# A change to a kernel

A Trainium2 kernel in raw Bass. Each change is traced through the code before it is run; then its result is given, and at the end why.

## The inputs

From the reference program:

~~~python
D_MODEL = 1024
BATCH = 1
SEQ = 512
DEPTH = 1
HEAD_DIM = 128
N_HEADS = D_MODEL // HEAD_DIM
GDN_HEADS = N_HEADS // 2
NSA_HEADS = N_HEADS - GDN_HEADS
GDN_WIDTH = GDN_HEADS * HEAD_DIM
NSA_WIDTH = NSA_HEADS * HEAD_DIM
GDN_CONV = 4
GDN_CHUNK = 64
CMP_BLOCK = 32
CMP_STRIDE = 16
SEL_BLOCK = 64
N_SELECT = 16
WINDOW = 512
Q_BLOCK = 128
D_FF = 2816
FFN_CONV = 3
N_GATES = 3
IN_SPLITS = (GDN_WIDTH, GDN_WIDTH, GDN_WIDTH, GDN_WIDTH, GDN_HEADS, GDN_HEADS,
             NSA_WIDTH, HEAD_DIM, HEAD_DIM, HEAD_DIM, HEAD_DIM, HEAD_DIM, HEAD_DIM,
             N_GATES * NSA_HEADS)
N_IN = 4 * GDN_WIDTH + 2 * GDN_HEADS + NSA_WIDTH + 6 * HEAD_DIM + N_GATES * NSA_HEADS
EPS = 1e-6
NEG_INF = -1e30
FORCE_BONUS = 1e4
POOL_WIDTH = D_MODEL // 2
POOL_GROUPS = 4
POOL_GROUP_WIDTH = POOL_WIDTH // POOL_GROUPS
POOL_WINDOWS = (2, 4, 8, 16)
CONV_WIDTH = D_MODEL // 2
CONV_KERNEL = 31
N_BRANCHES = 2
IN_WIDTH = POOL_WIDTH + 2 * CONV_WIDTH + N_BRANCHES * D_MODEL
def setup_inputs(seed=0):
    out = dict(first_inputs(seed))
    for name, value in second_inputs(seed + 1).items():
        if name != "x":
            out[name + "_2"] = value
    return out
def setup_inputs(seed=0):
    import zlib
    import numpy as np
    out = dict(_drawn_inputs(seed))
    spreads = {}
    factors = {'norm1_w': 8.0,
     'gdn_out_norm_w': 8.0,
     'nsa_q_norm_w': 8.0,
     'nsa_k_norm_cmp': 45.268,
     'nsa_k_norm_slc': 21.926,
     'nsa_k_norm_win': 8.0,
     'cmp_k_pos': 45.818,
     'cmp_k_w1': 2.761,
     'cmp_k_w2': 2.863,
     'cmp_v_pos': 64.0,
     'norm2_w': 7.225,
     'ffn_conv_b': 7.922,
     'ada_b_2': 5.859,
     'norm1_g_2': 5.164,
     'b_in_2': 64.0,
     'pool_scale_2': 20.548,
     'dw_bias_2': 64.0,
     'conv_ln_g_2': 58.104,
     'conv_ln_b_2': 200.0,
     'norm2_g_2': 32.64}
    for name, (base, spread) in spreads.items():
        noise = np.random.default_rng([zlib.crc32(name.encode()), seed]).standard_normal(out[name].shape)
        drawn = base * np.exp(spread * noise) if base else spread * noise
        out[name] = __import__('jax').numpy.asarray(drawn.astype(out[name].dtype))
    for name, factor in factors.items():
        out[name] = (out[name] * factor).astype(out[name].dtype)
    return out
~~~

## The kernel

This version passes the check below. Parts that the changes do not touch are left out, as marked.

~~~python
import numpy as np
import concourse.bass as bass
from concourse import mybir
from contextlib import ExitStack
F32 = mybir.dt.float32
U32 = mybir.dt.uint32
ALU = mybir.AluOpType
ACT = mybir.ActivationFunctionType
X = mybir.AxisListType.X
P = 128
S = 512
D = 1024
KT = D // P
NC = S // P
# ... lines 15 to 19 left out
NCMP = (S - 32) // 16 + 1
CMP_L, CMP_STRIDE = 32, 16
FF = 2816
FT = FF // P
SLOTS = 4
WIDE = FF // 2
LEVELS = 7
MANY = 14
NROW = 2 * HD + 2 * NH + 3 * NH
TAPS = 31
PW = (2, 4, 8, 16)
HEADS, TOPK, NKEYS = 8, 16, 128
RING = 9
BATCH = 2
# ... lines 34 to 38 left out
def _cols(widths):
    out, at = {}, 0
    for name, w in widths:
        out[name] = (at, at + w)
# ... lines 43 to 50 stand in the diff
    ("kn_cmp", 1), ("kn_slc", 1), ("kn_win", 1), ("pos_k", CMP_L), ("pos_v", CMP_L), ("fconv", 2 * FT * 3),
    ("fbias", 2 * FT), ("b_in", 28), ("pscale", 4), ("dw", 4 * TAPS), ("dwb", 4), ("lng", 4), ("lnb", 4)])
# ... lines 53 to 58 stand in the diff
    FIRST[_n] = _at
    _at += _b
SLOTS2 = 3
# ... lines 62 to 64 left out
CHUNK = 8
# ... lines 66 to 80 left out
SIDE = [p for p in [*range(1, 53), *range(82, 105)] if p % 3]
# ... lines 82 to 87 left out
for _c, _p in enumerate((104, 2 * TILE + 4, 3 * TILE + 4, 3 * TILE + 30)):
# ... lines 89 to 125 left out
def build(nc, a, out):
    ctx = ExitStack()
    with ctx:
# ... lines 129 to 132 left out
        hT = h_all[:, 0:KT * S].rearrange("p (k n) -> p k n", n=S)
        ring = sb("ring", [P, SLOTS, WIDE])
        const = sb("const", [P, NCONST])
        param = sb("param", [P, NPARAM])
# ... lines 137 to 139 left out
        mod = sb("mod", [P, 2, 48])
        eff = sb("eff", [P, 4, KT])
        silc = sb("silc", [P, 2, KT])
# ... lines 143 to 145 left out
        def area(at, *dims):
            n = int(np.prod(dims))
            assert at + n <= AR, (at, n)
            v = arena[:, at:at + n]
            names = "abcde"[:len(dims)]
            if len(dims) == 1:
                return v
            return v.rearrange("p (" + " ".join(names) + ") -> p " + " ".join(names),
                               **dict(zip(names[1:], dims[1:])))
        def cst(name):
            return const[:, CONST[name][0]:CONST[name][1]]
        def par(name, i=0, n=1):
            b = PARAM[name][0] + i
            return param[:, b:b + n]
        def mat(name):
            return mats[:, MATS[name][0]:MATS[name][1]]
# ... lines 162 to 167 stand in the diff
        kswn = area(11264, 2, S)
        vrow = area(12288, NC, 2, HD)
        roww = area(13312, KT, NROW)
        cv = area(15520, 2, S)
# ... lines 172 to 198 left out
        kcp = area(0, 2, CMP_L, NCMP)
        hid = area(19008, 2, NCMP)
# ... lines 201 to 274 left out
        PS = ctx.enter_context(nc.psum_tensor("PS", [P, 8, S], F32))
# ... lines 276 to 292 left out
        blocks_done = sem("blocks_done")
        ada_used = sem("ada_used")
# ... lines 295 to 318 left out
        h_ready = sem("h_ready")
# ... lines 320 to 333 left out
        inputs_loaded = sem("inputs_loaded")
        rest_loaded = sem("rest_loaded")
        rows_loaded = sem("rows_loaded")
# ... lines 337 to 349 left out
        modcol_done = sem("modcol_done")
        negm_ready = sem("negm_ready")
        normed = sem("normed")
# ... lines 353 to 357 left out
        params_loaded = sem("params_loaded")
# ... lines 359 to 371 left out
        qkv_ready = sem("qkv_ready")
# ... lines 373 to 385 left out
        silu_c_ready = sem("silu_c_ready")
# ... lines 387 to 398 left out
        vec_step = sem("vec_step")
# ... lines 400 to 410 left out
        zq_ready = sem("zq_ready")
        slot_ready = [sem(f"slot{j}_ready") for j in range(SLOTS)]
# ... lines 413 to 418 stand in the diff
                return sg_ready, 28 * half + m + 1
            if name == "branch":
# ... lines 421 to 429 left out
            return 2 + TURN[name, half, m] % SLOTS2
        block = ctx.enter_context(nc.Block())
# ... lines 432 to 444 stand in the diff
                with sp.Fori(lo, blocks // SLOTS) as i:
                    for j in range(SLOTS):
                        sp.wait_ge(blocks_done, FIRST[name] + i * SLOTS + j - SLOTS + 1)
                        if name == "down":
                            src = a[name][bass.ds(i * 2 + j // 2, 1)].rearrange("o p n -> p (o n)")[:, (j % 2) * WIDE:(j % 2 + 1) * WIDE]
                        else:
                            src = a[name][bass.ds(i * SLOTS + j, 1)].rearrange("o p n -> p (o n)")
                        sp.dma_start(ring[:, j, :width], src).then_inc(slot_ready[j], 16)
            for t, (name, half, m) in enumerate(ORDER):
                if (name, half, m) == ("query", 1, KT):
                    sp.wait_ge(fin_ready, 1)
                    sp.dma_start(out[0], prow).then_inc(out_done, 16)
                if t < SLOTS2:
                    sp.wait_ge(blocks_done, FIRST["down"] + 13 + t)
                else:
                    sp.wait_ge(half_done, t - SLOTS2 + 1)
                if name == "down":
                    c, k = divmod(m, KT)
                    lo, hi = c * CHUNK * P, min(FT, (c + 1) * CHUNK) * P
                    sp.dma_start(w2[:, t % SLOTS2, 0:hi - lo], a[name][k][:, lo:hi]).then_inc(slot_ready[t % SLOTS2], 16)
                else:
                    sp.dma_start(w2[:, t % SLOTS2, :], a[name][m]).then_inc(slot_ready[t % SLOTS2], 16)
            for c in range(1, NC - 1):
                sp.wait_ge(fin_ready, c + 1)
                sp.dma_start(out[c], prow).then_inc(out_done, 16)
            for v in range(2):
                sp.wait_ge(fin_ready, NC + 1 + v)
                sp.dma_start(out[NC - 1][:, v * S:(v + 1) * S], prow[:, v * S:(v + 1) * S]).then_inc(out_done, 16)
            sp.wait_ge(out_done, 16 * (NC + 1))
        @block.tensor
        def _(pe):
            def mm(o, l, r, start=True, stop=True):
                return nc.tensor.matmul(o, l, r, start=start, stop=stop)
            def tiles(j, n=KT):
                return [ring[:, j, k * P:(k + 1) * P] for k in range(n)]
            def gemm(name, rhs, freed, base, first=0, last=None, h=None, n=S):
                last = dict((n, b) for n, b, _ in STREAM)[name] if last is None else last
                with pe.Fori(first // SLOTS, last // SLOTS) as i:
                    for j in range(SLOTS):
                        pe.wait_ge(slot_ready[j], 16 * (FIRST[name] // SLOTS) + 16 + i * 16)
                        pe.wait_ge(freed, base + i * SLOTS + j - 3)
                        for k, w in enumerate(tiles(j)):
                            if j == 0 and h is not None:
                                pe.wait_ge(h_ready, KT * h + k + 1)
                            ins = mm(PS[:, j, :n], w, rhs[:, k, :], k == 0, k == KT - 1)
                        ins.then_inc(blocks_done, 1)
            def norm(n, w=S):
                if n:
                    pe.wait_ge(sq_used, SUMS[n] + KT)
                    mm(PS[:, 7, :w], ones, ssum[:, :w]).then_inc(sq_used, 1)
                    return
                for k in range(KT):
                    pe.wait_ge(sq_ready, KT * n + k + 1)
                    mm(PS[:, 7, :w], ones, sq[:, k % 2, :w], k == 0, k == KT - 1).then_inc(sq_used, 1)
            def columns(src, blk, g):
# ... lines 500 to 517 stand in the diff
                mm(PS[0:MANY, b, :], cst("strip")[:, MANY - 1 - row:2 * MANY - 1 - row], sq[:, t % 2, :], t == first, t == final
                   ).then_inc(hm_used, 1)
            def spread(i, row, src, b, freed):
                pe.wait_ge(hm_normed, freed)
                mm(PS[:, b, :], ident[0:MANY, row:row + 1].to_broadcast([MANY, P]), src).then_inc(hm_bc, 1)
            def gate_sums():
                pe.wait_ge(g_ready, 1)
                mm(PS[:, 4, 0:16], cst("upper"), gsm[:, 5, :])
                mm(PS[:, 4, 16:32], ones, gsm[:, 5, :]).then_inc(gc_done, 1)
            def decay(h):
# ... lines 528 to 535 left out
                mm(PS[:, 2, :], ones, Ug[:, h, :, :].rearrange("p c n -> p (c n)"))
                mm(PS[:, 3, :], ones, Ib[:, h, :, :].rearrange("p c n -> p (c n)"))
# ... lines 538 to 544 left out
            def turn(i):
                if i == 0:
                    pe.wait_ge(mod_ready, 2)
                elif i == 1:
# ... lines 549 to 551 left out
                for c in range(NC):
                    t = slice(c * P, (c + 1) * P)
                    ins = nc.tensor.transpose(PS[:, 6 + i % 2, t], qkv[:, 8 + i if i < 4 else i, t], ident)
                ins.then_inc(tr_ready, 1)
            pe.wait_ge(row_evac, 2 * NC)
            for m in range(24):
                j = m % SLOTS
                b = j if m < 12 else m % 2
                pe.wait_ge(slot_ready[j], 16 * (m // SLOTS + 1))
                if m >= 14:
                    pe.wait_ge(zq_ready, m - 13)
                elif m >= 4:
                    pe.wait_ge(conv_ready, m - 3)
# ... lines 565 to 578 stand in the diff
                    many_sum(m - 2, 0, 7, 7)
                if 11 <= m < 19:
                    i = m - 11
                    if i == 0:
                        pe.wait_ge(hm_recip, 1)
                    spread(i, i // 2 + 4 * (i % 2), rs[0:MANY, 0, :], 7, i)
                if m in (13, 15, 17, 19):
                    decay((m - 13) // 2)
                if m >= 19:
                    for i in ((0,), (1, 2), (3, 4), (5, 6), (7,))[m - 19]:
                        turn(i)
            pe.wait_ge(zq_ready, 12)
            for h in range(NH):
                pe.wait_ge(am_ready, h + 1)
                for c in range(NC):
                    ins = nc.tensor.transpose(PS[:, h, c * P:(c + 1) * P], Am[:, h, c, :], ident)
# ... lines 595 to 601 left out
            def second(i, h, final=False):
                pe.wait_ge(y_ready, i * NH + h + 1)
                pe.wait_ge(tt_ready, i * NH + h + 3)
                if not final:
# ... lines 606 to 621 left out
            pe.wait_ge(tt_ready, NH * LEVELS)
# ... lines 623 to 638 left out
            def compress(z):
                for b in range(4):
                    j = b
                    pe.wait_ge(slot_ready[j], 16 * (FIRST["cmp"] // SLOTS + z + 1))
# ... lines 643 to 645 left out
                    ins.then_inc(blocks_done, 1)
# ... lines 647 to 676 left out
            for h in range(NH):
                many_sum(MANY + h, MANY, MANY + 3, 5)
# ... lines 679 to 683 left out
            for h in range(NH):
                spread(MANY + h, 8 + h, rs[0:MANY, 0, :], 6 + h % 2, 13 + h)
            compress(1)
            for z in range(2):
                pe.wait_ge(hid_ready, z + 1)
# ... lines 689 to 695 stand in the diff
            mm(PS[:, 4, :NCMP], ones, sq[:, 0, :NCMP]).then_inc(hs_used, 1)
            pe.wait_ge(hs_normed, 1)
            pe.wait_ge(vc_ready, 1)
            def scores(n):
# ... lines 700 to 708 left out
                mm(PS[:, 4, :NCMP], q, kct[:, :NCMP]).then_inc(sc_done, 1)
            scores(0)
            scores(1)
            for n in range(NC * NH):
# ... lines 713 to 718 left out
                for k in range(c + 1):
                    nc.tensor.transpose(PS[:, 6, k * P:(k + 1) * P], Pm[:, n % 2, 0, k * P:(k + 1) * P], ident)
                for k in range(c + 1):
                    nc.tensor.transpose(PS[:, 7, k * P:(k + 1) * P], Pm[:, n % 2, 1, k * P:(k + 1) * P], ident)
                nc.tensor.transpose(PS[:NCMP, 5, P:2 * P], Pc[:, n % 2, :NCMP], ident
# ... lines 724 to 732 left out
                mm(o, vcr[:NCMP, :], PT[:NCMP, n % 2, 8, :], False, True).then_inc(av_done, 1)
# ... lines 734 to 740 left out
            for m in range(KT):
                if m == 1:
                    pe.wait_ge(ada_2_used, 4 * SLOTS)
# ... lines 744 to 747 left out
                for u in range(2):
                    q = 2 * m + u
                    pe.wait_ge(slot_ready[q % SLOTS], 16 * ((FIRST["down"] + q) // SLOTS + 1))
# ... lines 751 to 753 left out
                    ins.then_inc(blocks_done, 1)
            norm(2, HF)
            pe.wait_ge(ada_2_used, 8 * SLOTS)
# ... lines 757 to 759 left out
            def weights(name, s, m):
                t = TURN[name, s, m]
                pe.wait_ge(slot_ready[t % SLOTS2], 16 * (FIRST["down"] // SLOTS + 4 + t // SLOTS2 + 1))
# ... lines 763 to 765 left out
            def expand(m):
                w = weights("up", 1, m)
                if m == 0:
                    pe.wait_ge(h_ready, KT * 3)
# ... lines 770 to 780 left out
            def project(s, m):
                for k, w in enumerate(weights("w_in_2", s, m)):
                    if s == 0 and m == 0:
                        pe.wait_ge(h_ready, KT * 3 + k + 1)
# ... lines 785 to 850 left out
            def row_pair(p, start, stop):
# ... lines 852 to 857 left out
                rows = range(1 if p in SIDE else BATCH)
# ... lines 859 to 872 left out
            def broadcast_row(i):
                pe.wait_ge(hr_ready, 4)
                pe.wait_ge(brow_ready, i)
                for k in range(4):
                    n_ = 4 * (i % 2) + k
                    col = mod[:, 1, 40 + n_:41 + n_] if i < 2 else par("final", n_)
# ... lines 879 to 895 left out
            pe.wait_ge(ada_2_used, 12 * SLOTS)
# ... lines 897 to 904 left out
            mm(PS[:, 5, :HF], ones, ssum3).then_inc(sq3_used, 1)
# ... lines 906 to 918 left out
            def beside(p):
# ... lines 920 to 950 left out
                for m, at in enumerate(WOUT_AT):
# ... lines 952 to 975 left out
        def _(act):
            n = Count()
            A = nc.scalar.activation
            act.wait_ge(params_loaded, 16)
            A(silc[:, 0, :], par("c", 0, KT), ACT.Silu).then_inc(silu_c_ready, 1)
# ... lines 981 to 986 stand in the diff
                    if KT * z + k >= 2:
                        act.wait_ge(sq_used, SUMS[z] + k - 1)
                    if final is not None:
                        act.wait_ge(final, base + k + 1)
                    A(sq[:, k % 2, :w], xT[:, k, :w], ACT.Square).then_inc(sq_ready, 1)
                    act.wait_ge(sq_ready, n(sq_ready))
# ... lines 993 to 1002 stand in the diff
            act.wait_ge(inputs_loaded, 32)
            norm(0, 0, lambda k: mod[:, 0, k:k + 1])
            for c in range(NC):
                act.wait_ge(rows_done, c + 1)
                A(vrow[:, c, :, :].rearrange("p z d -> p (z d)"), PS[:, c, :2 * HD], ACT.Copy).then_inc(row_evac, 1)
                act.wait_ge(row_evac, n(row_evac))
                A(small[:, c, :], PS[:, c, 2 * HD:NROW], ACT.Copy).then_inc(row_evac, 1)
# ... lines 1010 to 1014 left out
            A(gsm[:, 3, :], gsm[:, 2, :], ACT.Ln, bias=one).then_inc(gate_ln, 1)
            A(gsm[:, 4, :], par("a_log", 0, 16), ACT.Exp).then_inc(gate_ea, 1)
            def square_many(t, src):
                if t >= 2:
                    act.wait_ge(hm_used, t - 1)
                A(sq[:, t % 2, :], src, ACT.Square).then_inc(hm_ready, 1)
# ... lines 1021 to 1027 stand in the diff
                if m < 8:
                    square_many(m, qkv[:, m, :])
                if m == 5:
                    act.wait_ge(e3_in, 1)
                    A(e3, g3, ACT.Exp).then_inc(e3_ready, 1)
                if m == 9:
                    root_many(8, rs[0:MANY, 0, :], 7)
            def decay(h):
                act.wait_ge(prep_ps, h + 1)
                act.wait_ge(dec_in, h + 1)
                A(eg, PS[:, 2, :], ACT.Exp).then_inc(eg_ready, 1)
                act.wait_ge(eg_ready, n(eg_ready))
# ... lines 1040 to 1045 stand in the diff
                act.wait_ge(zq_ready, n(zq_ready))
                if m in (13, 15, 17, 19):
                    decay((m - 13) // 2)
            square_many(8, mix[:, 4, :])
            square_many(9, mix[:, 5, :])
            def keep_y(i, h):
                act.wait_ge(y_done, i * NH + h + 1)
                A(Y[:, h, :, :].rearrange("p c n -> p (c n)"), PS[:, h % 2, :], ACT.Copy).then_inc(y_ready, 1)
                act.wait_ge(y_ready, n(y_ready))
            with act.Fori(0, LEVELS - 2) as i:
# ... lines 1056 to 1058 left out
                n.leave(LEVELS - 2)
            for h in range(NH):
                keep_y(LEVELS - 2, h)
            for h in range(NH):
                act.wait_ge(uw_done, h + 1)
                A(Um[:, h, :, :].rearrange("p c n -> p (c n)"), PS[:, 2 * (h % 2), :], ACT.Copy).then_inc(u_ready, 1)
                act.wait_ge(u_ready, n(u_ready))
            for c in range(NC):
# ... lines 1067 to 1069 left out
                if c == 2:
                    root_many(MANY, rsB[0:MANY, :], 5)
                act.wait_ge(o_done, c + 1)
                A(oT[:, :, c * P:(c + 1) * P], PS[:, 1 + c % 2, :].rearrange("p (h n) -> p h n", h=NH), ACT.Copy).then_inc(o_ready, 1)
                act.wait_ge(o_ready, n(o_ready))
            for h in range(NH):
                square_many(MANY + h, oT[:, h, :])
            root_many(MANY + NH, rs[0:MANY, 0, :], 5)
            for z in range(2):
                act.wait_ge(blocks_done, FIRST["cmp"] + 4 * (z + 1))
                A(hidT[:NCMP, z, :], PS[:NCMP, z, :P], ACT.Silu).then_inc(hid_ready, 1)
                act.wait_ge(hid_ready, n(hid_ready))
            act.wait_ge(hid_turned, 1)
            for z in range(2):
                A(hid[:, z, :], PS[:, 2 + z, :NCMP], ACT.Copy).then_inc(hid_ready, 1)
            act.wait_ge(kc_done, 1)
            A(kct[:, :NCMP], PS[:, 0, :NCMP], ACT.Copy).then_inc(kc_ready, 1)
            act.wait_ge(kc_ready, n(kc_ready))
            A(vcr[:NCMP, :], PS[:NCMP, 1, :HD], ACT.Copy).then_inc(vc_ready, 1)
            act.wait_ge(hm_used, MANY + NH)
            A(sq[:, 0, :NCMP], kct[:, :NCMP], ACT.Square).then_inc(hs_ready, 1)
            act.wait_ge(hs_used, 1)
            A(rs[:, 1, :NCMP], PS[:, 4, :NCMP], ACT.Sqrt, bias=eps, scale=1.0 / HD).then_inc(hs_std, 1)
            def exps(t):
# ... lines 1094 to 1097 left out
                A(Pm[:, t % 2, 0, :N], PS[:, 2 * (t % 2), :N], ACT.Exp, bias=m[:, 4:5], scale=SCALE, accum_out=m[:, 7:8]).then_inc(p_ready, 1)
                A(Pm[:, t % 2, 1, :N], PS[:, 2 * (t % 2) + 1, :N], ACT.Exp, bias=m[:, 5:6], scale=SCALE, accum_out=m[:, 8:9]).then_inc(p_ready, 1)
                act.wait_ge(sc_sub, t + 1)
                A(Pc[:, t % 2, :NCMP], sc[:, t % 2, :NCMP], ACT.Exp, scale=SCALE, accum_out=m[:, 6:7]).then_inc(p_ready, 1)
            exps(0)
            exps(1)
            for t in range(NC * NH):
# ... lines 1105 to 1109 left out
                A(PT[:, t % 2, 0:c + 1, :], PS[:, 6, :N].rearrange("p (k q) -> p k q", q=P), ACT.Copy).then_inc(pt_act, 1)
                A(PT[:NCMP, t % 2, 8, :], PS[:NCMP, 5, P:2 * P], ACT.Copy).then_inc(pt_act, 1)
                act.wait_ge(av_done, t + 1)
                A(mix[:, 4 + h, c * P:(c + 1) * P], PS[:, 5, 2 * P:3 * P], ACT.Copy).then_inc(att_ready, 1)
# ... lines 1114 to 1124 left out
            def keep_block(s, m):
                act.wait_ge(half_done, TURN["w_in_2", s, m] + 1)
                src = PS[:, bank("w_in_2", s, m), :HF]
                t = (m - 4) // 2
                if m < 4:
# ... lines 1130 to 1132 left out
                    A(pT[m % 2][:, 16:], src, ACT.Identity, bias=par("b_in", m)).then_inc(sg_ready, 1)
# ... lines 1134 to 1178 left out
            def apply3(s):
                shift, col = (0, 2) if s == 1 else (24, 3)
# ... lines 1181 to 1197 left out
            def keep_rows(c, half, b):
                act.wait_ge(hr_done, 2 * c + half + 1)
                act.wait_ge(hr_ready, 2 * c + half)
                if c > 1:
                    act.wait_ge(dots_ready, TOPK * HEADS * (c - 1))
                    act.wait_ge(fin_sq, c - 1)
                A(hrow[:, c % 2, half * S:(half + 1) * S], PS[:, b, :], ACT.Copy).then_inc(hr_ready, 1)
# ... lines 1205 to 1271 left out
            def keep_x(c, v):
# ... lines 1273 to 1277 left out
                A(hrow[:, c % 2 if c < NC - 1 else 0, v * S:(v + 1) * S], PS[:, 7, :], ACT.Copy).then_inc(xrow_ready, 1)
            def deviation(c):
                act.wait_ge(fin_sq, c + 1)
                A(fin[:, 0:1], fin[:, 0:1], ACT.Sqrt, bias=eps, scale=1.0 / D).then_inc(fin_std, 1)
# ... lines 1282 to 1344 left out
            A(fin[:, 3:4], eps, ACT.Sqrt).then_inc(act_step, 1)
# ... lines 1346 to 1350 left out
            A(fin[:, 1:2], fin[:, 1:2], ACT.Sqrt, bias=fin[:, 2:3], scale=1.0 / D).then_inc(fin_std, 1)
        @block.vector
        def _(dve):
            n = Count()
            V = nc.vector
            def tt(o, x, y, op):
                return V.tensor_tensor(out=o, in0=x, in1=y, op=op)
            def ts(o, x, s1, s2, op0, op1):
                return V.tensor_scalar(o, x, s1, s2, op0, op1)
# ... lines 1360 to 1363 left out
            def last(v, many):
                return v.unsqueeze(len(v.shape)).to_broadcast(list(v.shape) + [many])
            def mid(v, *many):
                for q in many:
                    v = v.unsqueeze(1)
                return v.to_broadcast([v.shape[0], *many, v.shape[-1]])
            def flat(v):
# ... lines 1371 to 1388 stand in the diff
                        ts(dst, w, c_, None, MUL, ALU.bypass).then_inc(vec_step, 1)
                    else:
                        stt(dst, w, c_, dst, MUL, ADD).then_inc(used if u else vec_step, 1)
                    dve.wait_ge(used if u else vec_step, n(used if u else vec_step))
            def norm(t, parts=((hT, 0, S, 0),)):
                dve.wait_ge(std_ready, t + 1)
                for h, lo, hi, fresh in parts:
                    r = rs[:, 0, max(lo, fresh):hi]
                    V.reciprocal(r, r).then_inc(vec_step, 1)
                    dve.wait_ge(vec_step, n(vec_step))
                    for k in range(KT):
# ... lines 1400 to 1418 stand in the diff
                stt(o[:, 3:], y[:, :S - 3], par("gconv", 4 * m), o[:, 3:], MUL, ADD).then_inc(conv_ready, 1)
                dve.wait_ge(conv_ready, n(conv_ready))
            def gate_logits():
                dve.wait_ge(row_evac, 2 * NC)
                tt(gsm[:, 0, :].rearrange("p (c h) -> p c h", h=NH), small[:, :, 0:NH], par("dt", 0, 16).rearrange("p (c h) -> p c h", h=NH), ADD).then_inc(vec_step, 1)
# ... lines 1424 to 1439 left out
            upper, strict = cst("upper"), cst("strict")
# ... lines 1441 to 1445 left out
            def decay_masks():
                dve.wait_ge(g_ready, 1)
                for h in range(NH):
                    tt(Ug[:, h], mid(upper, NC), last(gsm[:, 5, h::NH], P), MUL).then_inc(ug_ready if h == NH - 1 else vec_step, 1)
                    dve.wait_ge(ug_ready if h == NH - 1 else vec_step, n(ug_ready if h == NH - 1 else vec_step))
            def beta_masks():
                for h in range(NH):
                    tt(Ib[:, h], mid(ident, NC), last(beta[:, :, h], P), MUL).then_inc(ug_ready if h == NH - 1 else vec_step, 1)
# ... lines 1454 to 1457 left out
            def scale_many(i, dst, gain, b):
                dve.wait_ge(hm_bc, i + 1)
                stt(dst, dst, gain, PS[:, b, :], MUL, MUL).then_inc(hm_normed, 1)
# ... lines 1461 to 1463 left out
            def decay(h):
# ... lines 1465 to 1469 left out
                ts(d, d, 0.0, None, MIN, ALU.bypass).then_inc(dec_in, 1)
                dve.wait_ge(dec_in, n(dec_in))
                tt(m3, PS[:, 3, :].rearrange("p (c n) -> p c n", n=P), mid(strict, NC), MUL).then_inc(vec_step, 1)
# ... lines 1473 to 1477 left out
                tt(d3, d3, mid(upper, NC), MUL).then_inc(vec_step, 1)
# ... lines 1479 to 1481 left out
                tt(d, PS[:, 4, :], d, MUL).then_inc(vec_step, 1)
                dve.wait_ge(vec_step, n(vec_step))
# ... lines 1484 to 1496 stand in the diff
                    gate_prefix()
                if m == 6:
# ... lines 1499 to 1503 left out
                if m == 10:
                    inverse_many(1, rs[0:MANY, 0, :])
# ... lines 1506 to 1518 left out
            for i in range(8):
                dve.wait_ge(tr_ready, i + 1)
                h = i % NH
                src = PS[:, 6 + i % 2, :].rearrange("p (c n) -> p c n", n=P)
                if i < NH:
                    tt(vb[:, h], src, last(beta[:, :, h], P), MUL).then_inc(kv_done, 1)
                    dve.wait_ge(kv_done, n(kv_done))
                else:
                    tt(kd[:, h], src, last(e3[:, 0, h::NH], P), MUL).then_inc(vec_step, 1)
                    dve.wait_ge(vec_step, n(vec_step))
                    tt(kbg[:, h], src, last(kb[:, h::NH], P), MUL).then_inc(kv_done, 1)
# ... lines 1530 to 1542 left out
            for h in range(NH):
                level(h, 0)
                tt(TT[:, h], mid(ident, NC), Am[:, h], SUB).then_inc(vec_step, 1)
                dve.wait_ge(vec_step, n(vec_step))
            for h in range(NH):
                dve.wait_ge(tr_ready, 8 + h + 1)
                tt(Tm[:, h], mid(ident, NC), PS[:, h, :].rearrange("p (c n) -> p c n", n=P), SUB).then_inc(tt_ready, 1)
# ... lines 1550 to 1557 left out
            for h in range(NH):
                dve.wait_ge(pq_done, (LEVELS - 2) * NH + h + 1)
# ... lines 1560 to 1565 left out
            def windows(z):
                k_ = kcvc[:, z, :]
                win = bass.AP(k_.tensor, k_.offset, [list(k_.ap[0]), [1, CMP_L], [CMP_STRIDE, NCMP]])
                tt(kcp[:, z], win, last(par("pos_k" if z == 0 else "pos_v", 0, CMP_L), NCMP), ADD).then_inc(kcp_ready, 1)
            def scale_b(i):
                dst = mix[:, 4 + i, :] if i < 4 else kswn[:, i - 4, :]
# ... lines 1572 to 1713 left out
            def pool_diff(s, g):
                src = pT[g % 2]
# ... lines 1716 to 1724 left out
                for s_ in range(g + 1):
                    dst = (cs1, cs2)[s_ % 2]
                    d_ = 1 << s_
                    lo = 2 * d_ - 1
                    tt(dst[:, lo:], src[:, lo:], src[:, lo - d_:16 + HF - d_], ADD).then_inc(vec_step, 1)
                    dve.wait_ge(vec_step, n(vec_step))
                    src = dst
# ... lines 1732 to 1749 left out
            def tap(s, i):
# ... lines 1751 to 1753 left out
                done = dw_done if i == 4 * TAPS - 1 else vec_step
# ... lines 1755 to 1847 left out
            iota = cst("iota")
# ... lines 1849 to 1936 left out
            def side_row(p):
                w = wts[:, p % NB, 1:2]
                row = ring_e[:, (BATCH * p + 1) % RING, D:]
# ... lines 1940 to 1964 left out
            def finish_last():
# ... lines 1966 to 1976 left out
                ts(fin[:, 2:3], fin[:, 0:1], 1.0 / D, eps, MUL, ADD).then_inc(fin_ready, 1)
# ... lines 1978 to 1984 left out
            def beside(p):
# ... lines 1986 to 2016 left out
                for m, at in enumerate(UP_AT):
                    if p == at + 2:
                        expanded(m)
                for m, at in enumerate(DOWN_AT):
# ... lines 2021 to 2045 left out
                        route(r + 2, j)
                    if j % BATCH == BATCH - 1:
                        beside(r * SB + j // BATCH)
# ... lines 2049 to 2058 stand in the diff
            with pool.Fori(1, 12) as i:
                for j in range(SLOTS):
                    pool.wait_ge(ada_2_used, i * SLOTS + j - SLOTS + 1)
                    pool.dma_start(ring_2[:, j, :],
                                   a["ada_2"][bass.ds(i * SLOTS + j, 1)].rearrange("o p n -> p (o n)")
                                   ).then_inc(slot_2_ready[j], 16)
            for r in range(STEPS):
                pool.wait_ge(ecur_ready, r + 1)
                for j in range(TOPK):
# ... lines 2068 to 2071 left out
                    elif old >= 0:
# ... lines 2073 to 2085 left out
def constants():
# ... lines 2087 to 2108 left out
    strip = np.zeros((P, 2 * MANY - 1))
# ... lines 2110 to 2115 left out
def layout(i):
# ... lines 2117 to 2122 left out
    part = [w[:, at[n]:at[n + 1]] for n in range(14)]
# ... lines 2124 to 2178 left out
~~~

## The check

Each version is built for the chip and then run in the instruction-level simulator with its race detector on. The run must end, and the outputs must be finite and agree with the reference within bounds. A version can fail by a data race, a semaphore race, a deadlock, NaN or inf, wrong values, a read of memory that it has not written, or a refusal by the build. The simulator fills memory that was never written with NaN and refuses most reads of bytes that still belong to an earlier tile.

## Change 1, to the kernel above

~~~diff
--- before.py
+++ after.py
@@ -43,8 +43,8 @@
         at += w
     return out, at
 CONST, NCONST = _cols([
-    ("ident", P), ("ones", P), ("upper", P), ("strict", P), ("causal", P), ("levels", LEVELS * P),
-    ("cmpneg", NC * NCMP), ("cmpmask", NC * NCMP), ("poolcnt", 4 * 16), ("iota", 16), ("strip", 2 * MANY - 1), ("hscale", 1), ("eps", 1), ("one", 1)])
+    ("ident", P), ("ones", P), ("eps", 1), ("one", 1), ("upper", P), ("strict", P), ("causal", P), ("levels", LEVELS * P),
+    ("cmpneg", NC * NCMP), ("cmpmask", NC * NCMP), ("poolcnt", 4 * 16), ("iota", 16), ("strip", 2 * MANY - 1), ("hscale", 1)])
 PARAM, NPARAM = _cols([
     ("c", KT), ("c_2", KT), ("ada_b", 48), ("ada_b_2", 48), ("norm1", KT), ("norm2", KT), ("norm1_2", KT),
     ("norm2_2", KT), ("final", KT), ("gconv", 12 * 4), ("a_log", 16), ("dt", 16), ("onorm", 1), ("qnorm", 1),
@@ -53,6 +53,11 @@
 MATS, NMATS = _cols([("w2k", P), ("w2v", P), ("keys1", P), ("keys2", P), ("poolw", 4 * P)])
 STREAM = [("w_in", 24, D), ("cmp", 8, D), ("w_out", 8, D), ("up", 2 * FT, D),
           ("down", 16, WIDE)]
+HEAD_CONST = 2 * P + 2
+GROUPS0 = 4
+HEAD_SUMMED = [1, 2, 4, 6]
+HEAD_TURNED = [3, 5, 7, 8]
+SUMMED, TURNED = 9, 10
 FIRST = {}
 _at = 0
 for _n, _b, _w in STREAM:
@@ -162,6 +167,8 @@
         ident, ones, eps, one = cst("ident"), cst("ones"), cst("eps"), cst("one")
         acc = area(19008, 12, S)
         ring_a = area(26944, SLOTS, 2 * S)
+        ada_head = [area(0, KT, S), area(4096, KT, S), area(8192, KT, S), area(16960, KT, S)]
+        ada_row = area(25152, 2, S)
         qkv = area(0, 12, S)
         mix = area(6144, 8, S)
         kcvc = area(10240, 2, S)
@@ -413,6 +420,8 @@
         slot_a_ready = [sem(f"ada_slot{j}_ready") for j in range(SLOTS)]
         slot_2_ready = [sem(f"ada_2_slot{j}_ready") for j in range(SLOTS)]
         row_landed = [sem(f"expert_row{j}_ready") for j in range(RING)]
+        def ada_head_ready(g, u):
+            return (slot_a_ready if g < 2 else slot_2_ready)[2 * (g % 2) + u]
         def evicted(t):
             name, half, m = ORDER[t]
             if name == "w_in_2":
@@ -432,13 +441,15 @@
         @block.sync
         def _(sp):
             first = STREAM[0]
-            sp.dma_start(param[:], a["param"]).then_inc(params_loaded, 16)
+            sp.dma_start(param[:, 0:2 * KT], a["param"][:, 0:2 * KT]).then_inc(params_loaded, 16)
+            sp.dma_start(const[:, 0:HEAD_CONST], a["const"][:, 0:HEAD_CONST]).then_inc(inputs_loaded, 16)
             sp.dma_start(xT[:], a["x"]).then_inc(inputs_loaded, 16)
-            sp.dma_start(const[:], a["const"]).then_inc(inputs_loaded, 16)
-            sp.wait_ge(ada_used, 2 * SLOTS)
+            sp.dma_start(param[:, 2 * KT:], a["param"][:, 2 * KT:]).then_inc(rows_loaded, 16)
             sp.dma_start(roww, a["roww"]).then_inc(rows_loaded, 16)
+            sp.wait_ge(modcol_done, HEAD_SUMMED[2])
             for j in range(SLOTS):
                 sp.dma_start(ring[:, j, :D], a["w_in"][j]).then_inc(slot_ready[j], 16)
+            sp.dma_start(const[:, HEAD_CONST:], a["const"][:, HEAD_CONST:]).then_inc(rest_loaded, 16)
             sp.dma_start(mats[:], a["mats"]).then_inc(rest_loaded, 16)
             for name, blocks, width in STREAM:
                 lo = 1 if name == first[0] else 0
@@ -500,18 +511,47 @@
                 for q in range(4):
                     ins = mm(PS[:, 6, 48 * blk + 4 * g + q:48 * blk + 4 * g + q + 1], src[:, g, q * P:(q + 1) * P], ones[:, 0:1])
                 ins.then_inc(modcol_done, 1)
+            def ada_head_row(g):
+                for k in range(KT):
+                    if k % 4 == 0:
+                        pe.wait_ge(ada_head_ready(g, k // 4), 16)
+                    ins = mm(PS[0:1, g, :], silc[:, 0, k:k + 1], ada_head[g][:, k, :], k == 0, k == KT - 1)
+                ins.then_inc(modcol_done, 1)
+            def ada_head_columns(g):
+                pe.wait_ge(silu_c_ready, 2 + g + 1)
+                for q in range(4):
+                    ins = mm(PS[:, 6, 4 * g + q:4 * g + q + 1], ada_row[0:1, g % 2, q * P:(q + 1) * P], one[0:1, :])
+                ins.then_inc(modcol_done, 1)
+            def ada_sum(src, g, row, first=False, final=False):
+                ins = mm(PS[0:MANY, 6, :], cst("strip")[:, MANY - 1 - row:2 * MANY - 1 - row], src[:, g, :], first, final)
+                if final:
+                    ins.then_inc(modcol_done, 1)
+            def turn_ada(rows, many, ready):
+                pe.wait_ge(silu_c_ready, 2 + ready)
+                for q in range(4):
+                    ins = mm(PS[:, 6, q * many:(q + 1) * many], rows[0:many, q * P:(q + 1) * P], ident[0:many, 0:many])
+                ins.then_inc(modcol_done, 1)
+            pe.wait_ge(silu_c_ready, 1)
+            ada_head_row(0)
             pe.wait_ge(inputs_loaded, 32)
             norm(0)
-            for g in range(4):
-                pe.wait_ge(ada_used, SLOTS * (g + 1))
-                columns(acc, 0, g)
-            pe.wait_ge(rows_loaded, 16)
+            ada_head_row(1)
+            ada_head_columns(0)
+            ada_head_row(2)
+            ada_head_columns(1)
+            ada_head_row(3)
+            ada_head_columns(2)
+            ada_head_columns(3)
+            pe.wait_ge(rows_loaded, 32)
             for c in range(NC):
                 for k in range(KT):
-                    if c == 0:
-                        pe.wait_ge(h_ready, k + 1)
+                    if c == 0 and k < 4:
+                        pe.wait_ge(h_ready, 2 * (k + 1))
+                    elif c == 0:
+                        pe.wait_ge(normed, KT + k - 3)
                     ins = mm(PS[:, c, :NROW], hT[:, k, c * P:(c + 1) * P], roww[:, k, :], k == 0, k == KT - 1)
                 ins.then_inc(rows_done, 1)
+            pe.wait_ge(rest_loaded, 32)
             def many_sum(t, first, final, b):
                 pe.wait_ge(hm_ready, t + 1)
                 row = t if t < MANY else t - 6
@@ -565,14 +605,16 @@
                 for k, w in enumerate(tiles(j)):
                     ins = mm(PS[:, b, :], w, hT[:, k, :], k == 0, k == KT - 1)
                 ins.then_inc(blocks_done, 1)
-                if m == 2:
+                if m == 6:
+                    pe.wait_ge(ada_used, SLOTS * 4)
                     for g in range(4, 8):
-                        pe.wait_ge(ada_used, SLOTS * (g + 1))
-                        columns(acc, 0, g)
-                if m in (3, 5, 7, 9):
-                    g = 8 + (m - 3) // 2
-                    pe.wait_ge(ada_used, SLOTS * (g + 1))
-                    columns(acc, 0, g)
+                        ada_sum(acc, g, g - 4, g == 4)
+                if m == 14:
+                    pe.wait_ge(ada_used, SLOTS * 8)
+                    for g in range(8, 12):
+                        ada_sum(acc, g, g - 4, final=g == 11)
+                if m == 17:
+                    turn_ada(acc[:, 4, :], 8, GROUPS0 + 1)
                 if m == 3:
                     gate_sums()
                 if 2 <= m < 10:
@@ -689,7 +731,7 @@
                 ins = nc.tensor.transpose(PS[:, 2 + z, :NCMP], hidT[:NCMP, z, :], ident[:NCMP, :NCMP])
             ins.then_inc(hid_turned, 1)
             pe.wait_ge(hid_ready, 4)
-            pe.wait_ge(rest_loaded, 16)
+            pe.wait_ge(rest_loaded, 32)
             mm(PS[:, 0, :NCMP], mat("w2k"), hid[:, 0, :])
             mm(PS[:NCMP, 1, :HD], hid[:, 1, :], mat("w2v")).then_inc(kc_done, 1)
             pe.wait_ge(hs_ready, 1)
@@ -981,6 +1023,13 @@
             act.wait_ge(silu_c_ready, n(silu_c_ready))
             A(silc[:, 1, :], par("c_2", 0, KT), ACT.Silu).then_inc(silu_c_ready, 1)
             act.wait_ge(silu_c_ready, n(silu_c_ready))
+            def keep_head_rows():
+                for g in range(GROUPS0):
+                    act.wait_ge(modcol_done, HEAD_SUMMED[g] if g < 2 else max(HEAD_SUMMED[g], HEAD_TURNED[g - 2]))
+                    A(ada_row[0:1, g % 2, :], PS[0:1, g, :], ACT.Copy).then_inc(silu_c_ready, 1)
+            def keep_rows(dst, many, summed):
+                act.wait_ge(modcol_done, summed)
+                A(dst[0:many, :], PS[0:many, 6, :], ACT.Copy).then_inc(silu_c_ready, 1)
             def norm(z, col, shift, final=None, base=0, w=S, parts=None, done=0):
                 A(spare[:], eps, ACT.Sqrt).then_inc(act_step, 1)
                 for k in range(KT):
@@ -993,10 +1042,21 @@
                 act.wait_ge(sq_used, SUMS[z + 1])
                 A(rs[:, 0, :w], PS[:, 7, :w], ACT.Sqrt, bias=eps, scale=1.0 / D).then_inc(std_ready, 1)
                 act.wait_ge(std_ready, n(std_ready))
+                if z == 0:
+                    keep_head_rows()
                 act.wait_ge(mod_ready, min(z + 1, 3))
-                for q, part in enumerate([hT] if parts is None else parts):
+                if z == 0:
+                    for k in range(4):
+                        act.wait_ge(normed, k + 1)
+                        h = hT[:, k, :]
+                        A(h, h, ACT.Identity, bias=shift(k), scale=eff[:, col, k:k + 1]).then_inc(h_ready, 2)
+                        n(h_ready)
+                        n(h_ready)
+                    act.wait_ge(h_ready, KT)
+                    return
+                for q, part in enumerate(parts):
                     for k in range(KT):
-                        act.wait_ge(normed, KT * (done + q) + k + 1)
+                        act.wait_ge(normed, KT // 2 + KT * (done + q) + k + 1)
                         h = part[:, k, :]
                         A(h, h, ACT.Identity, bias=shift(k), scale=eff[:, col, k:k + 1]).then_inc(h_ready, 1)
                         act.wait_ge(h_ready, n(h_ready))
@@ -1021,7 +1081,14 @@
             def root_many(many, dst, b):
                 act.wait_ge(hm_used, many)
                 A(dst, PS[0:MANY, b, :], ACT.Sqrt, bias=eps[0:MANY], scale=cst("hscale")[0:MANY]).then_inc(hm_std, 1)
+            def first_tap(m):
+                act.wait_ge(blocks_done, m + 1)
+                A(cv[:, m % 2, :], PS[:, m % SLOTS, :], ACT.Copy, scale=par("gconv", 4 * m + 3)).then_inc(qkv_ready, 1)
+                n(qkv_ready)
+            first_tap(0)
             for m in range(12):
+                if m < 11:
+                    first_tap(m + 1)
                 act.wait_ge(conv_ready, m + 1)
                 A(qkv[:, m, :], cv[:, m % 2, :], ACT.Silu).then_inc(qkv_ready, 1)
                 act.wait_ge(qkv_ready, n(qkv_ready))
@@ -1040,6 +1107,8 @@
                 A(t1[:, h % 2, :], t1[:, h % 2, :], ACT.Exp).then_inc(dec_exp, 1)
                 act.wait_ge(dec_exp, n(dec_exp))
             for m in range(12, 24):
+                if m == 16:
+                    keep_rows(acc[:, 4, :], 8, SUMMED)
                 act.wait_ge(blocks_done, FIRST["w_in"] + m + 1)
                 dst = mix[:, m - 12, :] if m < 20 else (kcvc[:, m - 20, :] if m < 22 else kswn[:, m - 22, :])
                 A(dst, PS[:, m % 2, :], ACT.Silu if m < 16 else ACT.Copy).then_inc(zq_ready, 1)
@@ -1371,18 +1440,28 @@
                 return v.rearrange("p c n -> p (c n)")
             MUL, ADD, SUB, MAX, MIN = ALU.mult, ALU.add, ALU.subtract, ALU.max, ALU.min
             def modulation(blk, lo, hi):
-                dve.wait_ge(modcol_done, 12 * blk + hi // 4)
-                tt(mod[:, blk, lo:hi], PS[:, 6, 48 * blk + lo:48 * blk + hi], par("ada_b" if blk == 0 else "ada_b_2", lo, hi - lo), ADD).then_inc(vec_step, 1)
+                b = par("ada_b" if blk == 0 else "ada_b_2", lo, hi - lo)
+                if blk:
+                    dve.wait_ge(modcol_done, TURNED + hi // 4)
+                    tt(mod[:, blk, lo:hi], PS[:, 6, 48 * blk + lo:48 * blk + hi], b, ADD).then_inc(vec_step, 1)
+                elif lo == 0:
+                    dve.wait_ge(modcol_done, HEAD_TURNED[-1])
+                    dve.wait_ge(rows_loaded, 32)
+                    tt(mod[:, blk, lo:hi], PS[:, 6, lo:hi], b, ADD).then_inc(vec_step, 1)
+                else:
+                    dve.wait_ge(modcol_done, TURNED)
+                    tt(mod[:, blk, lo:hi].rearrange("p (g q) -> p q g", q=4), PS[:, 6, 0:hi - lo].rearrange("p (q g) -> p q g", q=4),
+                       b.rearrange("p (g q) -> p q g", q=4), ADD).then_inc(vec_step, 1)
                 dve.wait_ge(vec_step, n(vec_step))
                 for u, g in enumerate(("norm1", "norm2") if blk == 0 else ("norm1_2", "norm2_2")):
                     if lo <= 8 + 24 * u < hi:
                         stt(eff[:, 2 * blk + u, :], mod[:, blk, 8 + 24 * u:16 + 24 * u], 1.0, par(g, 0, KT), ADD, MUL).then_inc(mod_ready, 1)
                         dve.wait_ge(mod_ready, n(mod_ready))
-            def matvec(blk, g, weights, landed, used, dst, k0=0, k1=KT):
+            def matvec(blk, turn, weights, landed, used, dst, k0=0, k1=KT):
                 for k in range(k0, k1):
                     j, u = divmod(k, 2)
                     if u == 0:
-                        dve.wait_ge(landed[j], g * 16 + 16)
+                        dve.wait_ge(landed[j], turn * 16 + 32)
                     w = weights[:, j, u * S:(u + 1) * S]
                     c_ = silc[:, blk, k:k + 1]
                     if k == 0:
@@ -1400,19 +1479,16 @@
                         tt(h[:, k, :], xT[:, k, lo:hi], rs[:, 0, lo:hi], MUL).then_inc(normed, 1)
                         dve.wait_ge(normed, n(normed))
             dve.wait_ge(silu_c_ready, 2)
-            for g in range(3):
-                matvec(0, g, ring_a, slot_a_ready, ada_used, acc[:, g, :])
             dve.wait_ge(inputs_loaded, 32)
             norm(0)
-            matvec(0, 3, ring_a, slot_a_ready, ada_used, acc[:, 3, :])
             modulation(0, 0, 16)
+            for k in range(4, KT):
+                ts(hT[:, k, :], hT[:, k, :], eff[:, 0, k:k + 1], mod[:, 0, k:k + 1], MUL, ADD).then_inc(normed, 1)
+                dve.wait_ge(normed, n(normed))
             def conv(m):
                 dve.wait_ge(blocks_done, m + 1)
-                if m >= 2:
-                    dve.wait_ge(qkv_ready, m - 1)
                 o, y = cv[:, m % 2, :], PS[:, m % SLOTS, :]
-                ts(o, y, par("gconv", 4 * m + 3), None, MUL, ALU.bypass).then_inc(vec_step, 1)
-                dve.wait_ge(vec_step, n(vec_step))
+                dve.wait_ge(qkv_ready, 2 * m if m else 1)
                 for t in (1, 2):
                     stt(o[:, t:], y[:, :S - t], par("gconv", 4 * m + 3 - t), o[:, t:], MUL, ADD).then_inc(vec_step, 1)
                     dve.wait_ge(vec_step, n(vec_step))
@@ -1484,13 +1560,13 @@
                 tt(flat(At[:, h]), d, m, MUL).then_inc(prep_done, 1)
                 dve.wait_ge(prep_done, n(prep_done))
             for g in range(4, 8):
-                matvec(0, g, ring_a, slot_a_ready, ada_used, acc[:, g, :])
+                matvec(0, g - 4, ring_a, slot_a_ready, ada_used, acc[:, g, :])
+            dve.wait_ge(rest_loaded, 32)
             gate_logits()
             for m in range(12):
                 conv(m)
-                if m < 8:
-                    g = 8 + m // 2
-                    matvec(0, g, ring_a, slot_a_ready, ada_used, acc[:, g, :], 4 * (m % 2), 4 * (m % 2) + 4)
+                for q in range(4 * KT * m // 12, 4 * KT * (m + 1) // 12):
+                    matvec(0, 4 + q // KT, ring_a, slot_a_ready, ada_used, acc[:, 8 + q // KT, :], q % KT, q % KT + 1)
                 if m == 1:
                     gate_decay()
                 if m == 4:
@@ -2049,10 +2125,15 @@
             finish_last()
         @block.gpsimd
         def _(pool):
-            for t in range(12 * SLOTS):
+            for g in range(GROUPS0):
+                for u in range(2):
+                    pool.dma_start(ada_head[g].rearrange("p (t k) n -> p t (k n)", k=2)[:, 2 * u:2 * u + 2, :],
+                                   a["ada"][4 * g + 2 * u:4 * g + 2 * u + 2].rearrange("t p n -> p t n")).then_inc(ada_head_ready(g, u), 16)
+            pool.wait_ge(modcol_done, HEAD_SUMMED[1])
+            for t in range((12 - GROUPS0) * SLOTS):
                 if t >= SLOTS:
                     pool.wait_ge(ada_used, t - SLOTS + 1)
-                pool.dma_start(ring_a[:, t % SLOTS, :], a["ada"][t]).then_inc(slot_a_ready[t % SLOTS], 16)
+                pool.dma_start(ring_a[:, t % SLOTS, :], a["ada"][GROUPS0 * SLOTS + t]).then_inc(slot_a_ready[t % SLOTS], 16)
             pool.wait_ge(att_ready, NC * NH)
             for j in range(SLOTS):
                 pool.dma_start(ring_2[:, j, :], a["ada_2"][j]).then_inc(slot_2_ready[j], 16)
~~~

### Trace

1. The diff, in order.
   - CONST puts eps and one after ones. HEAD_CONST, GROUPS0, HEAD_SUMMED, HEAD_TURNED, SUMMED and TURNED are new.
   - ada_head (four areas) and ada_row are new. ada_head_ready maps groups 0, 1 to slot_a_ready and 2, 3 to slot_2_ready.
   - sync: param and const are split over params_loaded, inputs_loaded, rows_loaded and rest_loaded. The ada_used wait gives way to one on modcol_done.
   - PE: head rows in banks 0-3 and columns in bank 6; ada_sum and turn_ada in bank 6; mixed h_ready/normed waits; rest_loaded 32.
   - ACT: keep_head_rows, keep_rows, half of the affine in norm 0, first_tap.
   - DVE: modulation counts, matvec turns, half of the affine, conv without its first tap.
   - gpsimd: eight large loads, then 32 ring loads.

2. Arena. ada_head spans 0-4096, 4096-8192, 8192-12288 and 16960-21056. ada_row spans 25152-26176. roww is 13312-15520, vrow starts at 12288 and ring_a at 26944, so none of these collide. acc[:,4] starts at 19008+2048=21056, exactly where ada_head[3] ends, and acc[:,11] ends at 25152, where ada_row starts. qkv and mix overlay ada_head later, but their writers follow blocks_done, which follows the head matmuls on PE.

3. Does a partial load leave bytes unread? HEAD_CONST = 258 covers ident, ones, eps and one. param columns 0-16 are c and c_2, all that the Silu calls need. DVE waits `rows_loaded, 32` before ada_b and norm1. ACT reaches a_log and gconv only after rows_done, which PE raises after its own `rows_loaded, 32`. PE waits `rest_loaded, 32` before strip and upper, DVE before gate_logits, and ACT's hscale follows hm_used. Each shared DMA semaphore is awaited at its full 32. These close.

4. Weight semaphores. slot_a_ready[0..3] each get 16 from the head. The next increment on them comes after `pool.wait_ge(modcol_done, HEAD_SUMMED[1])`, that is after PE has passed all four waits for 16. Ring turn 0 then gives 32, matching `turn * 16 + 32`; turn 7 gives 144 = 7*16+32. slot_2_ready also carries 16 from the head, and block 1 uses the same +32. Its loads follow att_ready, long after the head is consumed. The Trainium skill's DMA page warns that two loads in flight on one semaphore can satisfy a wait early; here each reuse of a ring_a slot waits on ada_used for the previous turn.

5. Head counts on PE: row0 1, row1 2, col0 3, row2 4, col1 5, row3 6, col2 7, col3 8. This matches [1,2,4,6] and [3,5,7,8]. ACT copies bank g when the row is done: g=2 at max(4,3)=4, so ada_row slot 0 has been read by columns(0); g=3 at 6. silu_c_ready goes 2, then 3..6; columns(g) waits 3+g. Could ACT hold PE up? ACT reaches keep_head_rows after norm's sums, which PE issues before row1. There is no cycle. rows overwrite banks 0-3 only after columns(3) has waited for 6, when every copy is finished.

6. Affine halves. DVE raises normed to 8, then to 12. ACT does k=0..3, each `h_ready, 2`, ending at 8. PE waits 2,4,6,8 and then normed 9,10,11,12 (KT+k-3). Both scale operands come after mod_ready 1 or a DVE wait. Later ACT norms add KT//2 = 4, consistent with 12 on normed. The non-zero calls must pass parts, since the None default is gone; those calls are left out.

7. first_tap. qkv_ready is 1 after tap 0; then tap 1 is 2, silu 0 is 3, tap 2 is 4, silu 1 is 5, and tap 11 is 22. conv(m) waits 2m, or 1 for m=0, so ACT has finished bank m%4 before DVE reads it. Can tap m+1 destroy cv still in use? It writes slot (m+1)%2, last read by silu m-1 on ACT, which waited on qkv_ready, and last written by conv m-1, before conv_ready m. Tap m+1 runs on a different bank from conv m. PE's wait `conv_ready, m - 3` covers ACT's tap transitively, also at m=12 (bank 0, conv 8).

8. Late groups. DVE raises ada_used once per pair: 16 after groups 4-7, and 32 after conv(11), whose matvec trips are q=29..31. PE waits 16 at m=6 and 32 at m=14. By m=14 zq_ready 1 is already required, so conv(11) has finished and only the few trips behind it remain. There is no cycle in the printed lines.

9. Bank 6 accumulation. ada_sum starts at g=4 (m=6) and ends at g=11 (m=14), rows 0..7. Does another start clear its bits? many_sum and spread use bank 7, gate_sums and decay use banks 2-5, and turn uses bank 6 only from m=19. The PSUM page says that a start clears bits in its own bank and quadrants only. DVE's first read of bank 6 precedes hT, hence rows and m=6. It stands.

10. Turning. SUMMED=9 at m=14; ACT copies into acc[0:8,4] at its m=16, after PE read acc[:,4] at m=6. That raises silu_c_ready to 7 = 2+GROUPS0+1, PE's wait at m=17. ACT gets there after zq_ready 4, which PE m=17 requires too; ACT's copy waits only on 9. Output column q*8+g is read back as (q g) into (g q): right for a call of 16 to 48. turn(0) waits `mod_ready, 2` before rewriting bank 6. block 1 counts from TURNED=10.

11. Two keep_rows definitions share ACT's function. The call with acc runs before the later definition executes, so it binds the first.

12. Longer lives: acc[:,8:12] is now read at m=14 and acc[:,4] until m=17, where formerly PE was done at m=9. DVE's decay(0) follows prep at m=13. Whether Am, At or their temporaries overlay 21056-25152 is decided by lines left out; likewise the place of DVE's second modulation call, which must not precede what PE needs before m=17. The printed `mod_ready, 2` guard at turn(0) fits a late call. Nothing printed shows an overlap.

13. Operands. The K=1 matmul uses partitions 0:1 on both sides. The [8,128] by [8,8] matmul starts at partition 0. The DMA view of ada_head has [128,2,1024] on both sides, partitions outermost. The PSUM writes that the diff adds come from PE only and are fp32.

14. Weighed: every printed count agrees and every reused buffer has a closing wait. The riskiest new access is ACT's copy over acc[:,4], closed by `act.wait_ge(modcol_done, summed)` with SUMMED=9. The remaining doubt is aliasing of the longer-lived acc. The forecast is a pass.

Verdict before the run: it passes the check (chance of passing: 70 in 100).

### Result

The version passed the check.

## Why change 1 passed

A near version failed with a semaphore race:

~~~text
SemaphoreRace: PE (I-686) waits for semaphore $238 ada_slot0_ready >= 16, which can be met by Pool (I-15556) (incremented it to 16) and also by Pool (I-15564) (incremented it to 32): on hardware the wait may pass after either.
~~~

From that version to this one:

~~~diff
--- before.py
+++ after.py
@@ -2130,4 +2130,5 @@
                     pool.dma_start(ada_head[g].rearrange("p (t k) n -> p t (k n)", k=2)[:, 2 * u:2 * u + 2, :],
                                    a["ada"][4 * g + 2 * u:4 * g + 2 * u + 2].rearrange("t p n -> p t n")).then_inc(ada_head_ready(g, u), 16)
+            pool.wait_ge(modcol_done, HEAD_SUMMED[1])
             for t in range((12 - GROUPS0) * SLOTS):
                 if t >= SLOTS:
~~~

The weak point is that the head loads reuse the slot semaphores: `ada_head_ready(g, u)` gives groups 0 and 1 the four `slot_a_ready`, and the ring loads then add 16 to the same four.

PE waits for 16 on each of them in `ada_head_row(0)` and `ada_head_row(1)`. The line `pool.wait_ge(modcol_done, HEAD_SUMMED[1])` holds the ring loads until `modcol_done` is 2. Row 1's last matmul raises it to 2, after all four waits have passed. Only the head load can therefore meet each wait for 16; DVE's first ring wait is for 32 (`turn * 16 + 32`).

The near version differs by that line alone. Its first four ring loads need no `ada_used`, so a load that takes `ada_slot0_ready` to 32 could be in flight beside the one that takes it to 16. That is the pair the message names.

The rule comes from the message (one wait, two increments that can meet it). The Trainium skill's DMA page agrees: with two loads in flight on one semaphore, early completions of the second can fill the first's count. `ring_a` does not overlap `ada_head`, so the hazard is a read of weights that have not landed. Its harm on a chip was not run.

The trace in hindsight. Step 4 decided it: it quotes `pool.wait_ge(modcol_done, HEAD_SUMMED[1])` and places it after PE's four waits for 16. Step 6 misstates one line: `parts=None` is still the default in ACT's `norm`, and what is gone is the fallback `[hT] if parts is None else parts`. The recounts agree: 32 and 144 for ring turns 0 and 7; 1 to 8 for the head's `modcol_done`; 1 for tap 0 and 2m for each later tap m on `qkv_ready`; q = 29 to 31 after conv(11). Step 6 left open the calls of `norm` that must pass `parts`, and step 12 whether other buffers overlay the longer-lived `acc` and where the second modulation call stands. Both rested on left-out lines; the pass settles them for the checker.

To carry over. When a change adds an earlier load on a semaphore that a ring already uses, check that every wait for the earlier load's count has passed, or that the earlier load's own increments have all arrived, before the ring's first increment can be issued, even where the buffers do not overlap.
